# A change to a kernel

A Trainium2 kernel in raw Bass. Each change is traced through the code before it is run; then its result is given, and at the end why.

## The inputs

From the reference program:

~~~python
D_MODEL = 1024
BATCH = 1
SEQ = 512
DEPTH = 1
CHUNK = 64
BAND_CHUNKS = 9
ATTN_HEADS = 8
HEAD_DIM = 64
ATTN_WIDTH = ATTN_HEADS * HEAD_DIM
POOL_WINDOWS = (2, 4, 8, 16)
POOL_GROUPS = len(POOL_WINDOWS)
POOL_WIDTH = D_MODEL // 2
POOL_GROUP_DIM = POOL_WIDTH // POOL_GROUPS
MAX_REL_DIST = 256
N_REL = 2 * MAX_REL_DIST + 1
D_FF = 2816
CONV_WIDTH = 3
N_BRANCH = 2
IN_WIDTH = 3 * ATTN_WIDTH + POOL_WIDTH + N_BRANCH * D_MODEL
EPS = 1e-6
D_MIX = D_MODEL
GDN_HEADS = 4
GDN_DK = 128
GDN_DV = 128
GDN_CHUNK = 64
CONV_K = 4
A_LOG_MIN = 1.0
A_LOG_MAX = 8.0
DIFF_HEADS = 4
DIFF_D = 64
ROPE_THETA = 10000.0
Q_BLOCK = 128
LAMBDA_STD = 0.1
SUBLN_EPS = 1e-5
GDN_QK = GDN_HEADS * GDN_DK
GDN_V = GDN_HEADS * GDN_DV
DIFF_QK = DIFF_HEADS * 2 * DIFF_D
DIFF_V = DIFF_HEADS * 2 * DIFF_D
SPLIT_SIZES = (GDN_QK, GDN_QK, GDN_V, GDN_V, GDN_HEADS, GDN_HEADS,
               DIFF_QK, DIFF_QK, DIFF_V, DIFF_V)
D_IN_PROJ = sum(SPLIT_SIZES)
CONV_CH = 2 * GDN_QK + GDN_V
def setup_inputs(seed=0):
    out = dict(first_inputs(seed))
    for name, value in second_inputs(seed + 1).items():
        if name != "x":
            out[name + "_2"] = value
    return out
def setup_inputs(seed=0):
    import zlib
    import numpy as np
    out = dict(_drawn_inputs(seed))
    spreads = {}
    factors = {'b_gate': 8.0,
     'rel_bias': 4.597,
     'conv_b': 5.731,
     'w_norm_2': 5.555,
     'dt_bias_2': 8.0,
     'gdn_norm_w_2': 8.0,
     'q_norm_w_2': 8.0,
     'k_norm_w_2': 8.0,
     'lambda_q1_2': 6.196,
     'lambda_k1_2': 8.0,
     'subln_w_2': 8.0}
    for name, (base, spread) in spreads.items():
        noise = np.random.default_rng([zlib.crc32(name.encode()), seed]).standard_normal(out[name].shape)
        drawn = base * np.exp(spread * noise) if base else spread * noise
        out[name] = __import__('jax').numpy.asarray(drawn.astype(out[name].dtype))
    for name, factor in factors.items():
        out[name] = (out[name] * factor).astype(out[name].dtype)
    return out
~~~

## The kernel

This version passes the check below. Parts that the changes do not touch are left out, as marked.

~~~python
from contextlib import ExitStack
import concourse.bass as bass
from concourse import mybir
F32 = mybir.dt.float32
F32R = mybir.dt.float32r
ACT = mybir.ActivationFunctionType
ALU = mybir.AluOpType
AXX = mybir.AxisListType.X
P = 128
S = 512
D = 1024
KT = D // P
NT = S // P
HEADS, HD = 8, 64
PAIRS = HEADS // 2
CH = 64
GH = 4
DFF = 2816
FT = DFF // P
EPS, SUB_EPS = 1e-6, 1e-5
WINDOWS = (2, 4, 8, 16)
LEAD = 16
LAM_INIT = 0.8 - 0.6
NEG = -1e30
N_P1, N_MIX, N_WO, N_UP, N_DOWN, N_P2, N_OUT = 32, 8, 8, 2 * FT, 3 * 8, 32, 8
N_UNITS = N_P1 + N_MIX + N_WO + N_UP + N_DOWN + N_P2 + N_OUT
RING = 4
BODY = 8
C_MIXPRE, C_MIXPOST, C_FFNPRE, C_FFNPOST, C_NORM2 = 0, 8, 16, 24, 32
C_BGATE = 40
C_PSCALE = 56
C_CONV = 60
C_CONV2 = C_CONV + 4 * 2 * FT
C_GNORM = C_CONV2 + 4 * 12
C_QNORM, C_KNORM, C_SUBLN = C_GNORM + 1, C_GNORM + 2, C_GNORM + 3
N_COLS = C_GNORM + 4
(K_ID, K_UPPER, K_SAME, K_SWAP, K_NEG_T, K_STRICT_T, K_LEVEL) = range(7)
N_LEVELS = 6
N_MATS = K_LEVEL + 1 + N_LEVELS
R_ALOG, R_DT, R_LAM = 0, GH, 2 * GH
N_ROWS = R_LAM + 4 * HD
OUT_EARLY = [(k, r) for k in range(KT) for r in range(2 * GH) if r % GH < GH - 1]
OUT_LATE = [(k, r) for k in range(KT) for r in (GH - 1, 2 * GH - 1)]
class Tally:
    def __init__(self, name, sem, step=1, start=0):
        self.name, self.sem, self.step, self.n, self.per = name, sem, step, start, 0
    scope = 0
    def inc(self, ins):
        ins.then_inc(self.sem, self.step)
        self.n += self.step
        return self.now()
    def now(self):
        return self.at(self.n)
    def at(self, n):
        return (self, n, Tally.scope)
class Queue:
    def __init__(self, core, engine, sem):
        self.core, self.e, self.tally, self.seen = core, engine, sem, {}
    def on(self, *marks):
        for mark in marks:
            if mark is None:
                continue
            tally, n, scope = mark
            assert scope in (0, Tally.scope), "a mark of a loop that has ended"
            if self.seen.get((id(tally), scope), -1) >= n:
                continue
            self.seen[(id(tally), scope)] = n
            if scope:
                self.e.wait_ge(tally.sem, self.core.turn * tally.per + n)
            else:
                self.e.wait_ge(tally.sem, n)
        return self.e
    def on_apart(self, *marks):
        self.on(*marks)
        self.e.sem_inc(self.core.spare, 1)
        return self.e
    def mark(self, ins):
        return self.tally.inc(ins)
    def now(self):
        return self.tally.now()
class Core:
    def __init__(self, nc, ctx):
        self.nc, self.ctx, self.turn, self.loops, self.queues = nc, ctx, None, 0, []
        self.spare = ctx.enter_context(nc.semaphore("spare"))
    def queue(self, engine, name):
        q = Queue(self, engine, self.tally(name))
        self.queues.append(q)
        return q
    def tally(self, name, step=1, start=0):
        return Tally(name, self.ctx.enter_context(self.nc.semaphore(name)), step, start)
# ... lines 91 to 107 left out
PACE = (3, 1.7, 1.4, 1.5)
PER2 = (104, 35, 72, 19)
def build(nc, x_in, w_units, w_ba, cols_in, mats_in, rope_in, rows_in, relb_in, window_in,
          wgrp_in, out):
    ctx = ExitStack()
    with ctx:
        core = Core(nc, ctx)
        V = core.queue(nc.vector, "vector_done")
        A = core.queue(nc.scalar, "scalar_done")
        T = core.queue(nc.tensor, "tensor_done")
        G = core.queue(nc.gpsimd, "gpsimd_done")
        COMPUTE = [mybir.EngineType.PE, mybir.EngineType.Activation, mybir.EngineType.DVE,
                   mybir.EngineType.Pool]
        def sb(stack, name, shape, dt=F32):
            return stack.enter_context(nc.sbuf_tensor(name, shape, dt))
        X = sb(ctx, "X", [P, KT, S])
        h_place = nc.sbuf_base
        Hh = sb(ctx, "Hh", [P, KT, S], F32R)
        Hl = sb(ctx, "Hl", [P, KT, S], F32R)
        raw = sb(ctx, "raw", [P, RING, D])
        Wh = sb(ctx, "Wh", [P, RING, D], F32R)
        Wl = sb(ctx, "Wl", [P, RING, D], F32R)
        cols = sb(ctx, "cols", [P, N_COLS])
        ident = sb(ctx, "ident", [P, P])
        ones = sb(ctx, "ones", [P, 1])
        half = sb(ctx, "half", [P, 4 * NT])
        ssum = sb(ctx, "ssum", [P, S])
        RB = sb(ctx, "RB", [P, S])
        sq = sb(ctx, "sq", [P, 2, S])
        rstd = sb(ctx, "rstd", [P, NT])
        tmp = sb(ctx, "tmp", [P, 2, S])
        PS = ctx.enter_context(nc.psum_tensor("PS", [P, 8, S], F32))
        landed = [core.tally(f"unit_landed{s}", 16) for s in range(RING)]
        rounded = core.tally("unit_rounded")
        split = core.tally("unit_split", start=RING)
        used = core.tally("unit_used", start=RING)
        bank_free = [core.tally(f"bank{b}_free", start=1) for b in range(2)]
        nc.vector.sem_inc(split.sem, RING)
        nc.tensor.sem_inc(used.sem, RING)
        for t in bank_free:
            nc.vector.sem_inc(t.sem, 1)
        loaded_small = core.tally("small_loaded", 16)
        for dst, src in ((cols, cols_in), (ident, mats_in[:, 0, :])):
            loaded_small.inc(nc.scalar.dma_start(dst[:], src))
        loaded_x = [core.tally(f"x_loaded{n}", 16) for n in range(KT // 2)]
        for n in range(KT // 2):
            loaded_x[n].inc(nc.scalar.dma_start(X[:, 2 * n:2 * n + 2, :], x_in[:, 2 * n:2 * n + 2, :]))
        with nc.sync.Fori(0, N_UNITS // RING) as i:
            for s in range(RING):
                nc.sync.wait_ge(split.sem, i * RING + (s + 1))
                nc.sync.dma_start(raw[:, s, :], w_units[bass.ds(i * RING + s, 1)]
                                  .rearrange("a p n -> (a p) n")).then_inc(landed[s].sem, 16)
        class Dense:
            unit = 0
            ahead = 0
            group = 0
        class Norm:
            m = sum = rows = tiles = None
            sq_free, rb_read, waiting = [None, None], [None], []
        def split_unit():
            n = Dense.ahead
            Dense.ahead += 1
            s = n % RING
            rounded.inc(A.on(landed[s].at(16 * (n // RING + 1)), used.at(n + 1))
                        .activation(Wh[:, s, :], raw[:, s, :], ACT.Copy))
            split.inc(V.on(rounded.at(n + 1)).tensor_tensor(
                Wl[:, s, :], raw[:, s, :], Wh[:, s, :].bitcast(F32), ALU.subtract))
            landed[s].n = 16 * (n // RING + 1)
        def products(bank, rhs_h, rhs_l, ks, ready, first=True, last=True, fresh=True):
            n = Dense.unit
            s = n % RING
            tiles, sums = Norm.tiles, None
            Norm.tiles = None
            for j, (k, r) in enumerate(ks):
                if tiles:
                    mark, sums = next(tiles)
                    h_ready.append(mark)
                T.on(split.at(n + 1 + RING), *(ready(r) if ready else ()))
                wsl = slice(k * P, (k + 1) * P)
                for m, (a, b) in enumerate(((Wh, rhs_h), (Wh, rhs_l), (Wl, rhs_h))):
                    ins = nc.tensor.matmul(bank, a[:, s, wsl], b(r), start=first and j == 0 and m == 0,
                                           stop=last and j == len(ks) - 1 and m == 2)
                if sums:
                    sums()
                yield ins
        def unit(evac, rhs=None, ready=None, nk=KT, group=(True, True), k0=0, second=None):
            b = Dense.group % 2
            if rhs is None:
                rhs = (lambda k: Hh[:, k, :], lambda k: Hl[:, k, :])
            if Dense.ahead < N_UNITS:
                split_unit()
            if group[0]:
                T.on(bank_free[b].at(Dense.group // 2 + 1))
            bank = PS[:, b, :]
            ins = None
            if second is None:
                for ins in products(bank, *rhs, [(k, k0 + k) for k in range(nk)], ready,
                                    first=group[0], last=group[1]):
                    yield
            else:
                for ins in products(second[0], *second[1], [(k, k - 4) for k in range(4, 8)], ready):
                    yield
                for ins in products(bank, *rhs, [(k, k) for k in range(4)], ready):
                    yield
            done = used.inc(ins)
            Dense.unit += 1
            if group[1]:
                Dense.group += 1
                Norm.waiting.append(lambda: evac(bank, done, bank_free[b]))
                if Norm.rows and next(Norm.rows, Norm) is Norm:
                    Norm.rows = None
                while Norm.waiting and not Norm.rows:
                    Norm.waiting.pop(0)()
            yield
        def run(gen):
            for _ in gen:
                pass
        def finish_rms(m):
            m = V.mark(V.on(m).tensor_scalar(rstd[:], rstd[:], 1.0 / D, EPS, ALU.mult, ALU.add))
            m = G.mark(G.on(m).tensor_tensor(rstd[:], rstd[:], half[:, 0:NT], ALU.pow))
            yield
            for t in range(NT):
                ins = T.on(m).matmul(PS[:, 2, t * P:(t + 1) * P],
                                     rstd[:, t:t + 1].to_broadcast([P, P]), ident[:],
                                     start=True, stop=True)
            return T.mark(ins)
        def token_sums(src, at, ready):
            for t in range(NT):
                ins = T.on(ready).matmul(PS[:, 3, at + t:at + t + 1], src[:, t * P:(t + 1) * P],
                                         ones[:], start=True, stop=True)
            return T.mark(ins)
        def input_rows():
            m = V.mark(V.on(Norm.sum).tensor_reduce(
                rstd[:], PS[:, 3, 0:KT * NT].rearrange("p (k t) -> p t k", t=NT), AXX, ALU.add))
            m = yield from finish_rms(m)
            Norm.m = V.mark(V.on(m, *Norm.rb_read).tensor_copy(RB[:], PS[:, 2, :]))
        def square(k, ready):
            dst = sq[:, k % 2, :]
            a = A.mark(A.on(ready, Norm.sq_free[k % 2]).activation(dst, X[:, k, :], ACT.Square))
            def sums():
                Norm.sum = Norm.sq_free[k % 2] = token_sums(dst, k * NT, a)
            return sums
        def dense_input(k, col, ready):
            g = cols[:, col + k:col + k + 1]
            m = A.mark(A.on(*ready).activation(Hh[:, k, :], X[:, k, :], ACT.Copy, scale=g))
            return V.mark(V.on(m).scalar_tensor_tensor(
                out=Hl[:, k, :], in0=X[:, k, :], scalar=g, in1=Hh[:, k, :].bitcast(F32),
                op0=ALU.mult, op1=ALU.subtract))
        def add_normed(M, ready, col):
            m = token_sums(ssum, 0, ready)
            m = V.mark(V.on(m).tensor_copy(rstd[:], PS[:, 3, 0:NT]))
            chain = finish_rms(m)
            next(chain)
            try:
                next(chain)
            except StopIteration as end:
                m_r = end.value
            Norm.rb_read = [V.now(), *(t.now() for t in bank_free)]
            m_rb = A.mark(A.on(m_r, *Norm.rb_read).activation(RB[:], PS[:, 2, :], ACT.Copy))
            Norm.rb_read.append(m_rb)
            Norm.sq_free = [m_r, m_r]
            Norm.rows = input_rows()
            share = (0, 1, 0, 2, 0, 2, 0, 2)
            scaled = {}
            for k in range(KT):
                if share[k]:
                    m = G.mark(G.on(m_rb).tensor_tensor(M[:, k, :], M[:, k, :], RB[:], ALU.mult))
                    if share[k] == 2:
                        m = G.mark(G.on(m).tensor_tensor(X[:, k, :], X[:, k, :], M[:, k, :],
                                                         ALU.add))
                    scaled[k] = m
            Norm.rb_read.append(G.now())
            def tiles():
                for k in range(KT):
                    m = scaled.get(k)
                    if not share[k]:
                        m = V.mark(V.on(m_rb).tensor_tensor(M[:, k, :], M[:, k, :], PS[:, 2, :],
                                                            ALU.mult))
                    if share[k] < 2:
                        m = V.mark(V.on(m).tensor_tensor(X[:, k, :], X[:, k, :], M[:, k, :],
                                                         ALU.add))
                    yield dense_input(k, col, (m,)), square(k, m)
            Norm.tiles = tiles()
        m_small = loaded_small.now()
        V.mark(nc.vector.memset(ones[:], 1.0))
        m0 = V.mark(nc.vector.memset(half[:], -0.5))
        A.on(m0).activation(rstd[:], half[:, 0:NT], ACT.Copy)
        V.on(m_small)
        A.on(m_small)
        G.on(m0)
        def first_tiles():
            for k in range(KT):
                m = loaded_x[k // 2].now()
                if k == 4:
                    split_unit()
                yield dense_input(k, C_MIXPRE, (m,)), square(k, m)
        split_unit()
        Norm.tiles = first_tiles()
        Norm.rows = input_rows()
        h_ready = []
        T.on(m0, m_small)
        def attend(a, qt, b, Q, K, scale, bias, ready, bufs, banks):
            nk = (qt + 1) * P
            r0 = HD * a
            SBs, nmax, rsum, rinv, free = bufs
            s_ps = PS[:, banks["S"][b % 2], 0:nk]
            m_s = T.mark(T.on(*ready, free["S"][b % 2]).matmul(
                s_ps, Q[r0:r0 + HD, qt * P:(qt + 1) * P], K[r0:r0 + HD, 0:nk],
                start=True, stop=True))
            m_b = V.mark(V.on(m_s, free["P"][b % 2]).scalar_tensor_tensor(
                out=SBs[:, b % 2, 0:nk], in0=s_ps, scalar=scale, in1=bias, op0=ALU.mult, op1=ALU.add))
            free["S"][b % 2] = m_b
            m_x = V.mark(V.on(m_b).tensor_reduce(nmax[:, b:b + 1], SBs[:, b % 2, 0:nk], AXX, ALU.max,
                                                 negate=True))
            m_p = A.mark(A.on(m_x).activation(
                SBs[:, b % 2, 0:nk], SBs[:, b % 2, 0:nk], ACT.Exp, bias=nmax[:, b:b + 1], scale=1.0,
                accum_out=rsum[:, b:b + 1]))
            m_r = V.mark(V.on(m_p).reciprocal(rinv[:, b:b + 1], rsum[:, b:b + 1]))
            return m_p, m_r
        def turn_weights(qt, j, src, m_src, PTs, free, banks):
            nk = (qt + 1) * P
            bank = banks["PT"][j % 2]
            for kt in range(qt + 1):
                ins = T.on(m_src, free["PT"][j % 2]).transpose(
                    PS[:, bank, kt * P:(kt + 1) * P], src[:, kt * P:(kt + 1) * P], ident[:])
            m_read = T.mark(ins)
            m_t = A.mark(A.on(m_read, free["PTs"][j % 2]).activation(
                PTs[:, j % 2, 0:nk], PS[:, bank, 0:nk], ACT.Copy))
            free["PT"][j % 2] = m_t
            return m_read, m_t
        def apply_weights(qt, j, m_t, PTs, values, width, free, banks):
            for kt in range(qt + 1):
                ins = T.on(m_t, free["O"][j % 2]).matmul(
                    PS[:, banks["O"][j % 2], 0:width], PTs[:, j % 2, kt * P:(kt + 1) * P],
                    values(kt), start=(kt == 0), stop=(kt == qt))
            m = T.mark(ins)
            free["PTs"][j % 2] = m
            return m
        class Fill:
            gens = []
        def fill(steps):
            while steps > 0 and Fill.gens:
                try:
                    next(Fill.gens[0])
                    steps -= 1
                except StopIteration:
                    Fill.gens.pop(0)
        def fill_all():
            fill(1 << 30)
        b1 = ctx.enter_context(ExitStack())
        gates = sb(b1, "gates", [P, 16, S])
        AOh = sb(b1, "AOh", [P, 4, S], F32R)
# ... lines 360 to 367 left out
        Vt = sb(att, "Vt", [P, NT, P])
        SBs, PTs = sq, tmp
        Ot = V2[:].rearrange("p (t n) -> p t n", t=NT)
        nmax = sb(att, "nmax", [P, 8])
        rsum = sb(att, "rsum", [P, 8])
        rinv = sb(att, "rinv", [P, 8])
        U = ssum
        UW = Q2
        wgrp = sb(att, "wgrp", [P, 4, P])
        window = sb(att, "window", [P, 4, 2 * P + LEAD])
        rel_loaded = core.tally("rel_loaded", 16)
        rel_loaded.inc(G.on(loaded_x[-1].now()).dma_start(relb[:], relb_in))
        rel_loaded.inc(nc.gpsimd.dma_start(wgrp[:], wgrp_in))
        rel_loaded.inc(nc.gpsimd.dma_start(window[:], window_in))
        m_relb = G.mark(G.on(rel_loaded.now()).memset(relb[0:CH, :, S - CH:S], NEG))
        def pair_body(i):
            start = [q.now() for q in (V, A, T, G, *bank_free)]
            got = {}
            def to(name, dst):
                def evac(bank, done, freed):
                    freed.inc(V.on(done, Norm.m, *start).tensor_tensor(dst, bank, RB[:], ALU.mult))
                    got[name] = freed.now()
                return evac
            def flat(tile, idx):
                return tile[:, bass.ds(idx, 1), :].rearrange("p a n -> p (a n)")
            hr = (lambda r: (h_ready[r],))
            run(unit(to("q", Q2[:]), ready=hr))
            run(unit(to("k", K2[:]), ready=hr))
# ... lines 396 to 411 left out
            def turned(a, qt, b, m_p, m_r):
                free["P"][b % 2], m_t = turn_weights(qt, b, SBs[:, b % 2, :], m_p, PTs, free, banks)
                return (a, qt, b, m_t, m_r)
            def applied(a, qt, b, m_t, m_r):
                m = apply_weights(qt, b, m_t, PTs, lambda kt: Vt[:, kt, HD * a:HD * a + HD], HD,
                                  free, banks)
                free["O"][b % 2] = V.mark(V.on(m, m_r).tensor_scalar(
                    Ot[:, qt, HD * a:HD * a + HD], PS[:, 6 + b % 2, 0:HD], rinv[:, b:b + 1], None,
                    ALU.mult))
                return free["O"][b % 2]
# ... lines 422 to 469 left out
        def dense_loop(turns, units, groups, own, body):
            per = {q.tally: n for q, n in zip((V, A, T, G), own) if n}
            per.update({t: 16 * units // RING for t in landed})
            per.update({rounded: units, split: units, used: units})
            per.update({t: groups // 2 for t in bank_free})
            core.loop(turns, per, body, COMPUTE)
            Dense.unit += (turns - 1) * units
            Dense.ahead += (turns - 1) * units
            Dense.group += (turns - 1) * groups
# ... lines 479 to 484 left out
        def flat2(tile, idx):
            return tile[:, bass.ds(idx, 1), :].rearrange("p a n -> p (a n)")
        def split_into(dst_h, dst_l, idx, src, ready):
            m = A.mark(A.on(ready).activation(flat2(dst_h, idx), src, ACT.Copy))
            return V.mark(V.on(m).tensor_tensor(flat2(dst_l, idx), src,
                                                flat2(dst_h, idx).bitcast(F32), ALU.subtract))
        def mix_body(i):
# ... lines 492 to 498 left out
            for j in range(4):
                b = j % 2
                def evac(bank, done, freed):
                    m1 = V.mark(V.on(done, gated[2 * j + 1], last[b]).tensor_tensor(
                        tmp[:, b, :], bank, flat2(gates, i * 4 + j), ALU.mult))
                    m2 = freed.inc(V.e.tensor_tensor(
                        sq[:, b, :], PS[:, 2 + b, :], flat2(gates, i * 4 + (8 + j)), ALU.mult))
                    m3 = V.mark(V.on(m1, m2).tensor_tensor(tmp[:, b, :], tmp[:, b, :], sq[:, b, :],
                                                           ALU.add))
                    last[b] = split_into(Hh, Hl, i * 4 + j, tmp[:, b, :], m3)
                run(unit(evac, rhs=(lambda k: AOh[:, k, :], lambda k: AOl[:, k, :]),
                         second=(PS[:, 2 + b, :], (lambda k: PLh[:, k, :], lambda k: PLl[:, k, :]))))
        dense_loop(2, 4, 4, (12, 12, 0, 0), mix_body)
        ffn = ExitStack()
        def normed_out(M, groups, rhs, post_col, own, ready=None):
            def body(i):
                Norm.sum, Norm.sq_free = G.now(), [G.now(), G.now()]
                for j, ks in enumerate(groups):
                    def evac(bank, done, freed):
                        k = i * len(groups) + j
                        a = A.mark(A.on(done, Norm.sq_free[j % 2]).activation(
                            sq[:, j % 2, :], bank, ACT.Square))
                        freed.inc(A.on_apart(done).activation(
                            flat2(M, k), bank, ACT.Copy, scale=cols[:, bass.ds(post_col + k, 1)]))
                        Norm.sum = Norm.sq_free[j % 2] = G.mark(G.on(a, Norm.sum).tensor_tensor(
                            ssum[:], ssum[:], sq[:, j % 2, :], ALU.add))
                    for n, nk in enumerate(ks):
                        run(unit(evac, rhs=rhs, ready=ready, nk=nk, k0=KT * n,
                                 group=(n == 0, n == len(ks) - 1)))
            G.mark(G.on(Norm.m, V.now(), T.now()).memset(ssum[:], 0.0))
            n = len(groups)
            dense_loop(KT // n, sum(len(g) for g in groups), n, own, body)
            return G.now()
        b1.close()
        M1 = sb(ffn, "M1", [P, KT, S])
        T.on(V.now())
        A.on(V.now())
        m = normed_out(M1, [[KT]] * 4, None, C_MIXPOST, (0, 4, 0, 4))
        add_normed(M1, m, C_FFNPRE)
        h_ready = []
        ffn.close()
        ffn = ExitStack()
        Ah = sb(ffn, "Ah", [P, FT, S], F32R)
        Al = sb(ffn, "Al", [P, FT, S], F32R)
        A.on(V.now())
        ffn_up = ExitStack()
        conv = sb(ffn_up, "conv", [P, 2, 2, S])
        def up_body(first, tile0, n_units):
            start_v, start_a = V.now(), A.now()
            y_free = [None, None]
            c_free = [None, None]
            later = []
            def c4(j, tap):
                return cols[:, bass.ds(C_CONV + first * 4 + (4 * j + tap), 1)]
            def behind():
                for step in list(later):
                    later.remove(step)
                    try:
                        next(step)
                        later.append(step)
                    except StopIteration:
                        pass
            def rest(j, m, y):
                pair = j // 2 % 2
                v, c = conv[:, pair, 0, :], conv[:, pair, j % 2, :]
                for tap in (1, 0):
                    d = 2 - tap
                    m = V.mark(V.on(m).scalar_tensor_tensor(
                        out=c[:, d:], in0=y[:, 0:S - d], scalar=c4(j, tap), in1=c[:, d:],
                        op0=ALU.mult, op1=ALU.add))
                y_free[j % 2] = m
                if j % 2:
                    m = A.mark(A.on(m).activation(c, c, ACT.Gelu_apprx_tanh))
                    yield
                    m = c_free[pair] = V.mark(V.on(m).tensor_tensor(v, v, c, ALU.mult))
                    dst = flat2(Ah, tile0 + j // 2)
                    m = A.mark(A.on(m).activation(dst, v, ACT.Copy))
                    yield
                    c_free[pair] = V.mark(V.on(m).tensor_tensor(
                        flat2(Al, tile0 + j // 2), v, dst.bitcast(F32), ALU.subtract))
            for j in range(n_units):
                def evac(bank, done, freed, j=j):
                    c, y = conv[:, j // 2 % 2, j % 2, :], tmp[:, j % 2, :]
                    m = freed.inc(V.on(done, Norm.m, start_a, y_free[j % 2]).tensor_tensor(
                        y, bank, RB[:], ALU.mult))
                    behind()
                    m = A.mark(A.on_apart(m, start_v, start_a, c_free[j // 2 % 2]).activation(
                        c, y, ACT.Identity, bias=c4(j, 3), scale=c4(j, 2)))
                    later.append(rest(j, m, y))
                run(unit(evac, ready=lambda r: (h_ready[r],)))
            while later:
                behind()
        up_body(0, 0, 4)
        N_UP_TURN = 8
        dense_loop((N_UP - 4) // N_UP_TURN, N_UP_TURN, N_UP_TURN, (24, 16, 0, 0),
                   lambda i: up_body(i * N_UP_TURN + 4, i * (N_UP_TURN // 2) + 2, N_UP_TURN))
        ffn_up.close()
        M2 = nc.alloc_sbuf_tensor_at("M2", [P, KT, S], F32, offset=h_place)
        T.on(V.tally.at(V.tally.n - 24))
        m_ffn = V.now()
        A.on(m_ffn)
        m = normed_out(M2, [[KT, KT, FT - 2 * KT]] * 4,
                       (lambda k: Ah[:, k, :], lambda k: Al[:, k, :]), C_FFNPOST, (0, 4, 0, 4),
                       ready=lambda r: (m_ffn,) if r >= 2 * KT else ())
        m_out = m
        ffn.close()
        b2 = ctx.enter_context(ExitStack())
        mats = sb(b2, "mats", [P, N_MATS - 1, P])
        rope = sb(b2, "rope", [P, 3, S])
        rows = sb(b2, "rows", [P, N_ROWS])
        ba_w = sb(b2, "ba_w", [P, KT * 2 * GH])
        ba_h = sb(b2, "ba_h", [P, KT * 2 * GH], F32R)
        ba_l = sb(b2, "ba_l", [P, KT * 2 * GH], F32R)
        O = sb(b2, "O", [P, 2 * GH, S])
        ffn_done = [V.now(), A.now(), T.now(), used.at(Dense.unit + RING)]
        b2_loaded = core.tally("b2_loaded", 16)
        G.on(*ffn_done, *[t.now() for t in bank_free])
        for dst, src in ((mats, mats_in[:, 1:, :]), (rope, rope_in), (rows, rows_in)):
            b2_loaded.inc(nc.gpsimd.dma_start(dst[:], src))
        b2_loaded.inc(nc.gpsimd.dma_start(ba_w[:], w_ba.rearrange("p k n -> p (k n)")))
        def mat(k):
            return mats[:, k - 1, :]
        def over_tiles(ap):
            return ap.unsqueeze(1).to_broadcast([P, NT, P])
        def tiles(ap):
            return ap.rearrange("p (t n) -> p t n", t=NT)
        def over_cols(ap, n=P):
            return ap.unsqueeze(2).to_broadcast([P, ap.shape[1], n])
        glog = sb(b2, "glog", [P, GH, NT])
        gcum = sb(b2, "gcum", [P, GH, NT])
        beta = sb(b2, "beta", [P, GH, NT])
        beta_eg = sb(b2, "beta_eg", [P, GH, NT])
        to_end = sb(b2, "to_end", [P, GH, NT])
        chunk_decay = sb(b2, "chunk_decay", [P, GH, 2 * NT])
        small = sb(b2, "small", [P, 4, GH * NT])
        neg_lam = sb(b2, "neg_lam", [P, 1])
        subln = sb(b2, "subln", [P, 1])
        lam = sb(b2, "lam", [P, 4])
        lam_prod = sb(b2, "lam_prod", [P, 2, HD])
        ba = sb(b2, "ba", [P, 2 * GH, NT])
        add_normed(M2, m_out, C_NORM2)
        h_ready = []
        def scalars():
            lv = rows[:, R_LAM:].rearrange("p (a b d) -> p a b d", a=2, b=2)
            V.on(b2_loaded.now())
            A.on(b2_loaded.now())
            T.on(b2_loaded.now())
            m = V.mark(V.e.tensor_tensor(lam_prod[:], lv[:, :, 0, :], lv[:, :, 1, :], ALU.mult))
            m = V.mark(V.on(m).tensor_reduce(lam[:, 0:2], lam_prod[:], AXX, ALU.add))
            m = A.mark(A.on(m).activation(lam[:, 2:4], lam[:, 0:2], ACT.Exp))
            m = V.mark(V.on(m).tensor_tensor(neg_lam[:], lam[:, 3:4], lam[:, 2:3], ALU.subtract))
            m = V.mark(V.on(m).tensor_scalar(neg_lam[:], neg_lam[:], -LAM_INIT, None, ALU.add))
            V.mark(V.e.tensor_scalar(subln[:], cols[:, C_SUBLN:C_SUBLN + 1], 1.0 - LAM_INIT, None,
                                     ALU.mult))
            m = A.mark(A.e.activation(ba_h[:], ba_w[:], ACT.Copy))
            m = V.mark(V.on(m).tensor_tensor(ba_l[:], ba_w[:], ba_h[:].bitcast(F32), ALU.subtract))
            for k in range(KT):
                w = slice(2 * GH * k, 2 * GH * (k + 1))
                T.on(m, h_ready[k])
                for n, (a, b) in enumerate(((ba_h, Hh), (ba_h, Hl), (ba_l, Hh))):
                    ins = T.e.matmul(PS[0:2 * GH, 4, :], a[:, w], b[:, k, :],
                                     start=(k == 0 and n == 0), stop=(k == KT - 1 and n == 2))
            m = T.mark(ins)
            yield
            ba_rows = tmp[0:2 * GH, 0, :]
            m = V.mark(V.on(m).tensor_copy(ba_rows, PS[0:2 * GH, 4, :]))
            yield
# ... lines 666 to 670 left out
            m_ba = V.mark(V.on(m_ba, Norm.m).tensor_tensor(
                ba[:], PS[:, 5, 0:2 * GH * NT].rearrange("p (t n) -> p n t", t=NT),
                rstd[:].unsqueeze(1).to_broadcast([P, 2 * GH, NT]), ALU.mult))
            yield
            sm = [small[:, n, :].rearrange("p (h t) -> p h t", t=NT) for n in range(4)]
            m = A.mark(A.on(m_ba).activation(sm[0], ba[:, 0:GH, :], ACT.Exp, scale=-1.0))
            m = V.mark(V.on(m).tensor_scalar(sm[0], sm[0], 1.0, None, ALU.add))
            m_beta = V.mark(V.on(m).reciprocal(beta[:], sm[0]))
            m_y = V.mark(V.on(m_ba).tensor_tensor(
                sm[1], ba[:, GH:2 * GH, :], over_cols(rows[:, R_DT:R_DT + GH], NT), ALU.add))
            m = V.mark(V.on(m_y).tensor_scalar(sm[2], sm[1], -1.0, None, ALU.mult))
            m = V.mark(V.on(m).tensor_tensor(sm[2], sm[1], sm[2], ALU.max))
            m = A.mark(A.on(m).activation(sm[2], sm[2], ACT.Exp, scale=-1.0))
            m = V.mark(V.on(m).tensor_scalar(sm[2], sm[2], 1.0, None, ALU.add))
            m = A.mark(A.on(m).activation(sm[2], sm[2], ACT.Ln))
            m = V.mark(V.on(m).scalar_tensor_tensor(out=small[:, 2, :], in0=small[:, 1, :], scalar=0.0,
                                                    in1=small[:, 2, :], op0=ALU.max, op1=ALU.add))
            m2 = A.mark(A.e.activation(lam[:, 0:GH], rows[:, R_ALOG:R_ALOG + GH], ACT.Exp))
            m = V.mark(V.on(m, m2).tensor_tensor(sm[2], sm[2], over_cols(lam[:, 0:GH], NT), ALU.mult))
            m_g = V.mark(V.on(m).tensor_scalar(glog[:], sm[2], -1.0, None, ALU.mult))
            yield
            gl2 = glog[:].rearrange("p h t -> p (h t)")
            by_chunk = small[:, 2:4, :].rearrange("p a n -> p (a n)")
            m_c = V.mark(V.on(m_g).tensor_tensor(
                by_chunk.rearrange("p (n c) -> p n c", c=2), over_cols(gl2, 2),
                mat(K_SAME)[:, 0:P:CH].unsqueeze(1).to_broadcast([P, GH * NT, 2]), ALU.mult))
            n16 = GH * NT
            T.on(m_g).matmul(PS[:, 4, 0:n16], mat(K_UPPER), gl2, start=True, stop=True)
            T.e.matmul(PS[:, 4, n16:2 * n16], mat(K_SAME), gl2, start=True, stop=True)
            ins = T.on(m_c).matmul(PS[:, 4, 2 * n16:4 * n16], ones[:].to_broadcast([P, P]),
                                   by_chunk, start=True, stop=True)
            m = T.mark(ins)
            yield
            m_gc = V.mark(V.on(m).tensor_copy(gcum[:].rearrange("p h t -> p (h t)"), PS[:, 4, 0:n16]))
            m_d = V.mark(V.on(m_gc).tensor_tensor(small[:, 0, :], PS[:, 4, n16:2 * n16],
                                                  gcum[:].rearrange("p h t -> p (h t)"), ALU.subtract))
            A.mark(A.on(m_d).activation(to_end[:].rearrange("p h t -> p (h t)"), small[:, 0, :], ACT.Exp))
            A.mark(A.e.activation(chunk_decay[:].rearrange("p h t -> p (h t)"),
                                  PS[:, 4, 2 * n16:4 * n16], ACT.Exp))
            m = A.mark(A.e.activation(small[:, 1, :], gcum[:].rearrange("p h t -> p (h t)"), ACT.Exp))
            m = V.mark(V.on(m, m_beta).tensor_tensor(
                beta_eg[:].rearrange("p h t -> p (h t)"), beta[:].rearrange("p h t -> p (h t)"),
# ... lines 713 to 717 left out
        B = {n: sb(hb, "head_" + n, [P, S]) for n in names}
# ... lines 719 to 721 left out
        CQ, CK, CV = (C3[:, n, :] for n in range(3))
        Yc = sb(hb, "Yc", [P, 2, S])
        EG = ssum
# ... lines 725 to 738 left out
        B_SCAN, B_S, B_PT, B_A = 2, (3, 4), 5, (6, 7)
        def head(tile, i):
            return tile[:, bass.ds(i, 1), :].rearrange("p a n -> p (a n)")
        def row_of(scalars, bank, ready, rhs=None):
            for t in range(NT):
                ins = T.on(*ready).matmul(PS[:, bank, t * P:(t + 1) * P],
                                          scalars[:, t:t + 1].to_broadcast([P, P]),
                                          ident[:] if rhs is None else rhs, start=True, stop=True)
            return T.mark(ins)
        def per_tile(out, lhs, rhs, ready):
            for t in range(NT):
                ins = T.on(*ready).matmul(out(t), lhs(t), rhs(t), start=True, stop=True)
            return T.mark(ins)
        def tile_of(ap):
            return lambda t: ap[:, t * P:(t + 1) * P]
        def bank_tile(bank):
            return lambda t: PS[:, bank, t * P:(t + 1) * P]
        def turn_tiles(bank, src, ready):
            for t in range(NT):
                tok = slice(t * P, (t + 1) * P)
                ins = T.on(*ready).transpose(PS[:, bank, tok], src[:, tok], ident[:])
            return T.mark(ins)
        def blocks(ap, size, odd):
            return ap.rearrange("p (g two b) -> p g two b", two=2, b=size)[:, :, odd, :]
        class Head:
            def __init__(self):
                self.start = [q.now() for q in (V, A, T, G, *bank_free)]
                self.scan_done = self.diff_done = self.v_turned = None
        def conv_unit(st, i, j):
            c = C3[:, j, :]
            def tap(n):
                return cols[:, bass.ds(C_CONV2 + i * 12 + (4 * j + n), 1)]
# ... lines 771 to 777 left out
                def rest(m):
                    for n in (2, 1, 0):
                        yield
                        m = V.mark(V.on(m).scalar_tensor_tensor(
                            out=c[:, 3 - n:], in0=y[:, 0:S - 3 + n], scalar=tap(n),
                            in1=c[:, 3 - n:], op0=ALU.mult, op1=ALU.add))
                    st.y_free[j % 2] = m
                    st.convs.append(m)
# ... lines 786 to 788 left out
        def z_unit(st, branch):
            def evac(bank, done, freed):
                freed.inc(V.on(done, Norm.m, st.zs).tensor_tensor(Zr[:, branch, :], bank, RB[:],
                                                                  ALU.mult))
            return unit(evac, ready=st.h_ready)
        def qk_unit(st, name, j, col):
            def evac(bank, done, freed):
                y = Yc[:, j, :]
                run(st.taps[j])
                m = freed.inc(V.on(done, Norm.m, *st.start, st.y_free[j]).tensor_tensor(
                    y, bank, RB[:], ALU.mult))
                A.on(m, *st.start, st.diff_done, st.sq_read).activation(
                    B[name][:], y, ACT.Copy, scale=cols[:, col:col + 1])
                st.sq2[j] = A.mark(A.e.activation(sq[:, j, :], y, ACT.Square))
            return unit(evac, ready=st.h_ready)
        def v_unit(st):
            def evac(bank, done, freed):
                freed.inc(V.on(done, Norm.m, *st.start, st.v_turned).tensor_tensor(
                    B["Vd"][:], bank, RB[:], ALU.mult))
            return unit(evac, ready=st.h_ready)
        def prep(st, i, gates_too):
# ... lines 810 to 859 left out
            m = turn_tiles(B_A[0], B["LT"][:], (m_lt,))
            def level_mask(lv, read):
                return G.mark(G.on(m_lt, *read).tensor_tensor(
                    tiles(B["LmT"][:]), tiles(B["LT"][:]), over_tiles(mat(K_LEVEL + 1 + lv)),
                    ALU.mult))
# ... lines 865 to 877 left out
            for lv in range(1, N_LEVELS):
# ... lines 879 to 886 left out
                H = P // 2
# ... lines 888 to 1087 left out
            def __init__(self):
                self.gens, self.owed = [], 0.0
            def __call__(self, steps):
                for g in list(self.gens):
                    try:
                        next(g)
                    except StopIteration:
                        self.gens.remove(g)
                self.owed += steps
                fill(int(self.owed))
                self.owed -= int(self.owed)
# ... lines 1099 to 1135 left out
        def split_output(st, r):
            m = A.mark(A.on(*st.start).activation(Hh[:, r, :], O[:, r, :], ACT.Copy))
            out_ready[r] = V.mark(V.on(m, *st.start).tensor_tensor(
                Hl[:, r, :], O[:, r, :], Hh[:, r, :].bitcast(F32), ALU.subtract))
        def split_outputs(st):
            for r in range(2 * GH):
                if r % GH < GH - 1:
                    split_output(st, r)
                    yield
        def projected(blocks, final=False):
            for n, (k, r) in enumerate(blocks):
                unit_no, col = Dense.unit, n % KT
# ... lines 1148 to 1173 left out
        def next_head(i):
            stages(i + 1, i, None)
# ... lines 1176 to 1183 left out
def _units(np, w):
    k, n = w.shape
    return w.reshape(k // P, P, n // P, P).transpose(2, 1, 0, 3)
# ... lines 1187 to 1209 left out
    w_ba = np.ascontiguousarray(w2[:, n:n + 2 * GH].reshape(KT, P, 2 * GH).transpose(1, 0, 2))
    def by_part(v):
        return v.reshape(-1, P).T
# ... lines 1213 to 1215 left out
    cols = np.concatenate(
        [by_part(inp[k][0]) for k in ("norm_mix_pre", "norm_mix_post", "norm_ffn_pre",
                                      "norm_ffn_post", "w_norm_2", "b_gate", "pool_scale")]
        + [conv, conv2, by_part(inp["gdn_norm_w_2"][0])]
        + [np.concatenate([inp[k][0], inp[k][0]])[:, None] for k in ("q_norm_w_2", "k_norm_w_2")]
        + [by_part(inp["subln_w_2"][0])], axis=1)
    rows = np.concatenate([inp["a_log_2"][0], inp["dt_bias_2"][0], inp["lambda_q1_2"][0],
                           inp["lambda_k1_2"][0], inp["lambda_q2_2"][0], inp["lambda_k2_2"][0]])
    rows = np.broadcast_to(rows[None, :], (P, N_ROWS))
# ... lines 1225 to 1233 left out
    mats = [i == j, (i <= j) & same, same, (i // 64 == j // 64) & ((i % 64 + 32) % 64 == j % 64),
            np.where((i <= j) & same, 0.0, NEG), (i < j) & same]
    for lv in range(N_LEVELS):
# ... lines 1237 to 1239 left out
    mats = np.stack([m.astype(np.float32) for m in mats], axis=1)
# ... lines 1241 to 1245 left out
    rope = np.stack([np.concatenate([c, c, c, c]), np.concatenate([-s, s, -s, s]), causal], axis=1)
# ... lines 1247 to 1255 left out
def kernel(**inputs):
# ... lines 1257 to 1263 left out
    args = [nc.dram_tensor(k, v.shape, _mybir.dt.from_np(v.dtype), kind="ExternalInput").ap()
            for k, v in arrays.items()]
    out = nc.dram_tensor("out_0", (P, KT, S), _mybir.dt.float32, kind="ExternalOutput").ap()
# ... lines 1267 to 1271 left out
~~~

## The check

Each version is built for the chip and then run in the instruction-level simulator with its race detector on. The run must end, and the outputs must be finite and agree with the reference within bounds. A version can fail by a data race, a semaphore race, a deadlock, NaN or inf, wrong values, a read of memory that it has not written, or a refusal by the build. The simulator fills memory that was never written with NaN and refuses most reads of bytes that still belong to an earlier tile. The race detector takes semaphore waits and drains, with what follows from them, as order. Queue order serves between TensorE's matmuls and transposes, except in the row-tile case below; on another engine it does not order a compute instruction's write after an earlier compute instruction's read, whatever the distance. It also counts as data races, when nothing orders them, two engines on one PSUM bank and 32-partition quadrant, reads included; two matmuls from different row tiles of one tiling mode into one bank and quadrant; and two Pool instructions in which different Q7 cores both read or both write the same 16 partitions, the cores being counted from each operand's start partition. A wait on an engine's compute instruction covers its earlier compute instructions. Most reads of SBUF or PSUM bytes last written under another tensor's name are refused, padding included.

## Change 1, to the kernel above

~~~diff
--- before.py
+++ after.py
@@ -135,6 +135,13 @@
         RB = sb(ctx, "RB", [P, S])
         sq = sb(ctx, "sq", [P, 2, S])
         rstd = sb(ctx, "rstd", [P, NT])
+        rows = sb(ctx, "rows", [P, N_ROWS])
+        ba_w = sb(ctx, "ba_w", [P, KT * 2 * GH])
+        ba_h = sb(ctx, "ba_h", [P, KT * 2 * GH], F32R)
+        ba_l = sb(ctx, "ba_l", [P, KT * 2 * GH], F32R)
+        neg_lam = sb(ctx, "neg_lam", [P, 1])
+        subln = sb(ctx, "subln", [P, 1])
+        lam = sb(ctx, "lam", [P, 4])
         tmp = sb(ctx, "tmp", [P, 2, S])
         PS = ctx.enter_context(nc.psum_tensor("PS", [P, 8, S], F32))
         landed = [core.tally(f"unit_landed{s}", 16) for s in range(RING)]
@@ -161,25 +168,41 @@
             unit = 0
             ahead = 0
             group = 0
+            lazy = False
+            lo = None
         class Norm:
             m = sum = rows = tiles = None
             sq_free, rb_read, waiting = [None, None], [None], []
         def split_unit():
+            finish_split()
             n = Dense.ahead
             Dense.ahead += 1
             s = n % RING
             rounded.inc(A.on(landed[s].at(16 * (n // RING + 1)), used.at(n + 1))
                         .activation(Wh[:, s, :], raw[:, s, :], ACT.Copy))
+            landed[s].n = 16 * (n // RING + 1)
+            Dense.lo = lambda: split_lo(n)
+            if not Dense.lazy:
+                finish_split()
+        def finish_split():
+            lo, Dense.lo = Dense.lo, None
+            if lo:
+                lo()
+        def split_lo(n):
+            s = n % RING
             split.inc(V.on(rounded.at(n + 1)).tensor_tensor(
                 Wl[:, s, :], raw[:, s, :], Wh[:, s, :].bitcast(F32), ALU.subtract))
-            landed[s].n = 16 * (n // RING + 1)
         def products(bank, rhs_h, rhs_l, ks, ready, first=True, last=True, fresh=True):
             n = Dense.unit
             s = n % RING
             tiles, sums = Norm.tiles, None
             Norm.tiles = None
             for j, (k, r) in enumerate(ks):
+                if Norm.rows and j == 2 and not tiles:
+                    next(Norm.rows)
                 if tiles:
+                    if j == 4:
+                        split_unit()
                     mark, sums = next(tiles)
                     h_ready.append(mark)
                 T.on(split.at(n + 1 + RING), *(ready(r) if ready else ()))
@@ -194,7 +217,7 @@
             b = Dense.group % 2
             if rhs is None:
                 rhs = (lambda k: Hh[:, k, :], lambda k: Hl[:, k, :])
-            if Dense.ahead < N_UNITS:
+            if Dense.ahead < N_UNITS and not Norm.tiles:
                 split_unit()
             if group[0]:
                 T.on(bank_free[b].at(Dense.group // 2 + 1))
@@ -223,7 +246,7 @@
             for _ in gen:
                 pass
         def finish_rms(m):
-            m = V.mark(V.on(m).tensor_scalar(rstd[:], rstd[:], 1.0 / D, EPS, ALU.mult, ALU.add))
+            m = V.mark(V.on(m).tensor_scalar(rstd[:], PS[:, 3, 0:NT], 1.0 / D, EPS, ALU.mult, ALU.add))
             m = G.mark(G.on(m).tensor_tensor(rstd[:], rstd[:], half[:, 0:NT], ALU.pow))
             yield
             for t in range(NT):
@@ -231,21 +254,22 @@
                                      rstd[:, t:t + 1].to_broadcast([P, P]), ident[:],
                                      start=True, stop=True)
             return T.mark(ins)
-        def token_sums(src, at, ready):
+        def input_rows():
+            row = ssum[0:1, :]
+            m = V.mark(V.on(Norm.sum).tensor_copy(row, PS[0:1, 3, :]))
+            yield
             for t in range(NT):
-                ins = T.on(ready).matmul(PS[:, 3, at + t:at + t + 1], src[:, t * P:(t + 1) * P],
-                                         ones[:], start=True, stop=True)
-            return T.mark(ins)
-        def input_rows():
-            m = V.mark(V.on(Norm.sum).tensor_reduce(
-                rstd[:], PS[:, 3, 0:KT * NT].rearrange("p (k t) -> p t k", t=NT), AXX, ALU.add))
+                ins = T.on(m).matmul(PS[:, 3, t:t + 1], row[:, t * P:(t + 1) * P], ones[0:1, :],
+                                     start=True, stop=True)
+            m = T.mark(ins)
             m = yield from finish_rms(m)
             Norm.m = V.mark(V.on(m, *Norm.rb_read).tensor_copy(RB[:], PS[:, 2, :]))
         def square(k, ready):
             dst = sq[:, k % 2, :]
             a = A.mark(A.on(ready, Norm.sq_free[k % 2]).activation(dst, X[:, k, :], ACT.Square))
             def sums():
-                Norm.sum = Norm.sq_free[k % 2] = token_sums(dst, k * NT, a)
+                Norm.sum = Norm.sq_free[k % 2] = T.mark(T.on(a).matmul(
+                    PS[0:1, 3, :], ones[:], dst, start=(k == 0), stop=(k == KT - 1)))
             return sums
         def dense_input(k, col, ready):
             g = cols[:, col + k:col + k + 1]
@@ -254,9 +278,10 @@
                 out=Hl[:, k, :], in0=X[:, k, :], scalar=g, in1=Hh[:, k, :].bitcast(F32),
                 op0=ALU.mult, op1=ALU.subtract))
         def add_normed(M, ready, col):
-            m = token_sums(ssum, 0, ready)
-            m = V.mark(V.on(m).tensor_copy(rstd[:], PS[:, 3, 0:NT]))
-            chain = finish_rms(m)
+            for t in range(NT):
+                ins = T.on(ready).matmul(PS[:, 3, t:t + 1], ssum[:, t * P:(t + 1) * P], ones[:],
+                                         start=True, stop=True)
+            chain = finish_rms(T.mark(ins))
             next(chain)
             try:
                 next(chain)
@@ -298,9 +323,8 @@
         def first_tiles():
             for k in range(KT):
                 m = loaded_x[k // 2].now()
-                if k == 4:
-                    split_unit()
                 yield dense_input(k, C_MIXPRE, (m,)), square(k, m)
+        split_unit()
         split_unit()
         Norm.tiles = first_tiles()
         Norm.rows = input_rows()
@@ -379,6 +403,9 @@
         rel_loaded.inc(G.on(loaded_x[-1].now()).dma_start(relb[:], relb_in))
         rel_loaded.inc(nc.gpsimd.dma_start(wgrp[:], wgrp_in))
         rel_loaded.inc(nc.gpsimd.dma_start(window[:], window_in))
+        rows_loaded = core.tally("rows_loaded", 16)
+        rows_loaded.inc(nc.gpsimd.dma_start(rows[:], rows_in))
+        rows_loaded.inc(nc.gpsimd.dma_start(ba_w[:], w_ba.rearrange("p k n -> p (k n)")))
         m_relb = G.mark(G.on(rel_loaded.now()).memset(relb[0:CH, :, S - CH:S], NEG))
         def pair_body(i):
             start = [q.now() for q in (V, A, T, G, *bank_free)]
@@ -529,11 +556,25 @@
             n = len(groups)
             dense_loop(KT // n, sum(len(g) for g in groups), n, own, body)
             return G.now()
+        lv = rows[:, R_LAM:].rearrange("p (a b d) -> p a b d", a=2, b=2)
+        V.on(rows_loaded.now())
+        lam_prod = tmp[:, 0, 0:2 * HD].rearrange("p (a d) -> p a d", a=2)
+        m = V.mark(V.on(V.now()).tensor_tensor(lam_prod, lv[:, :, 0, :], lv[:, :, 1, :], ALU.mult))
+        m = V.mark(V.on(m).tensor_reduce(lam[:, 0:2], lam_prod, AXX, ALU.add))
+        m = A.mark(A.on(m).activation(lam[:, 2:4], lam[:, 0:2], ACT.Exp))
+        m = V.mark(V.on(m).tensor_tensor(neg_lam[:], lam[:, 3:4], lam[:, 2:3], ALU.subtract))
+        m = V.mark(V.on(m).tensor_scalar(neg_lam[:], neg_lam[:], -LAM_INIT, None, ALU.add))
+        V.mark(V.e.tensor_scalar(subln[:], cols[:, C_SUBLN:C_SUBLN + 1], 1.0 - LAM_INIT, None,
+                                 ALU.mult))
+        m = A.mark(A.on(rows_loaded.now()).activation(ba_h[:], ba_w[:], ACT.Copy))
+        m_ba_w = V.mark(V.on(m).tensor_tensor(ba_l[:], ba_w[:], ba_h[:].bitcast(F32), ALU.subtract))
         b1.close()
         M1 = sb(ffn, "M1", [P, KT, S])
-        T.on(V.now())
-        A.on(V.now())
-        m = normed_out(M1, [[KT]] * 4, None, C_MIXPOST, (0, 4, 0, 4))
+        m_mix = V.now()
+        T.on(V.tally.at(V.tally.n - 3))
+        A.on(m_mix)
+        m = normed_out(M1, [[KT]] * 4, None, C_MIXPOST, (0, 4, 0, 4),
+                       ready=lambda r: (m_mix,) if r == KT - 1 else ())
         add_normed(M1, m, C_FFNPRE)
         h_ready = []
         ffn.close()
@@ -581,6 +622,7 @@
                     c, y = conv[:, j // 2 % 2, j % 2, :], tmp[:, j % 2, :]
                     m = freed.inc(V.on(done, Norm.m, start_a, y_free[j % 2]).tensor_tensor(
                         y, bank, RB[:], ALU.mult))
+                    finish_split()
                     behind()
                     m = A.mark(A.on_apart(m, start_v, start_a, c_free[j // 2 % 2]).activation(
                         c, y, ACT.Identity, bias=c4(j, 3), scale=c4(j, 2)))
@@ -588,10 +630,12 @@
                 run(unit(evac, ready=lambda r: (h_ready[r],)))
             while later:
                 behind()
+        Dense.lazy = True
         up_body(0, 0, 4)
         N_UP_TURN = 8
         dense_loop((N_UP - 4) // N_UP_TURN, N_UP_TURN, N_UP_TURN, (24, 16, 0, 0),
                    lambda i: up_body(i * N_UP_TURN + 4, i * (N_UP_TURN // 2) + 2, N_UP_TURN))
+        Dense.lazy = False
         ffn_up.close()
         M2 = nc.alloc_sbuf_tensor_at("M2", [P, KT, S], F32, offset=h_place)
         T.on(V.tally.at(V.tally.n - 24))
@@ -605,17 +649,12 @@
         b2 = ctx.enter_context(ExitStack())
         mats = sb(b2, "mats", [P, N_MATS - 1, P])
         rope = sb(b2, "rope", [P, 3, S])
-        rows = sb(b2, "rows", [P, N_ROWS])
-        ba_w = sb(b2, "ba_w", [P, KT * 2 * GH])
-        ba_h = sb(b2, "ba_h", [P, KT * 2 * GH], F32R)
-        ba_l = sb(b2, "ba_l", [P, KT * 2 * GH], F32R)
         O = sb(b2, "O", [P, 2 * GH, S])
         ffn_done = [V.now(), A.now(), T.now(), used.at(Dense.unit + RING)]
         b2_loaded = core.tally("b2_loaded", 16)
         G.on(*ffn_done, *[t.now() for t in bank_free])
-        for dst, src in ((mats, mats_in[:, 1:, :]), (rope, rope_in), (rows, rows_in)):
+        for dst, src in ((mats, mats_in[:, 1:, :]), (rope, rope_in)):
             b2_loaded.inc(nc.gpsimd.dma_start(dst[:], src))
-        b2_loaded.inc(nc.gpsimd.dma_start(ba_w[:], w_ba.rearrange("p k n -> p (k n)")))
         def mat(k):
             return mats[:, k - 1, :]
         def over_tiles(ap):
@@ -631,27 +670,12 @@
         to_end = sb(b2, "to_end", [P, GH, NT])
         chunk_decay = sb(b2, "chunk_decay", [P, GH, 2 * NT])
         small = sb(b2, "small", [P, 4, GH * NT])
-        neg_lam = sb(b2, "neg_lam", [P, 1])
-        subln = sb(b2, "subln", [P, 1])
-        lam = sb(b2, "lam", [P, 4])
-        lam_prod = sb(b2, "lam_prod", [P, 2, HD])
         ba = sb(b2, "ba", [P, 2 * GH, NT])
         add_normed(M2, m_out, C_NORM2)
         h_ready = []
         def scalars():
-            lv = rows[:, R_LAM:].rearrange("p (a b d) -> p a b d", a=2, b=2)
-            V.on(b2_loaded.now())
-            A.on(b2_loaded.now())
-            T.on(b2_loaded.now())
-            m = V.mark(V.e.tensor_tensor(lam_prod[:], lv[:, :, 0, :], lv[:, :, 1, :], ALU.mult))
-            m = V.mark(V.on(m).tensor_reduce(lam[:, 0:2], lam_prod[:], AXX, ALU.add))
-            m = A.mark(A.on(m).activation(lam[:, 2:4], lam[:, 0:2], ACT.Exp))
-            m = V.mark(V.on(m).tensor_tensor(neg_lam[:], lam[:, 3:4], lam[:, 2:3], ALU.subtract))
-            m = V.mark(V.on(m).tensor_scalar(neg_lam[:], neg_lam[:], -LAM_INIT, None, ALU.add))
-            V.mark(V.e.tensor_scalar(subln[:], cols[:, C_SUBLN:C_SUBLN + 1], 1.0 - LAM_INIT, None,
-                                     ALU.mult))
-            m = A.mark(A.e.activation(ba_h[:], ba_w[:], ACT.Copy))
-            m = V.mark(V.on(m).tensor_tensor(ba_l[:], ba_w[:], ba_h[:].bitcast(F32), ALU.subtract))
+            m = m_ba_w
+            T.on(m)
             for k in range(KT):
                 w = slice(2 * GH * k, 2 * GH * (k + 1))
                 T.on(m, h_ready[k])
@@ -689,6 +713,9 @@
             m = V.mark(V.on(m, m2).tensor_tensor(sm[2], sm[2], over_cols(lam[:, 0:GH], NT), ALU.mult))
             m_g = V.mark(V.on(m).tensor_scalar(glog[:], sm[2], -1.0, None, ALU.mult))
             yield
+            V.on(b2_loaded.now())
+            A.on(b2_loaded.now())
+            T.on(b2_loaded.now())
             gl2 = glog[:].rearrange("p h t -> p (h t)")
             by_chunk = small[:, 2:4, :].rearrange("p a n -> p (a n)")
             m_c = V.mark(V.on(m_g).tensor_tensor(
~~~

### Trace

1. The hunks in order.
 - `rows`, `ba_w`, `ba_h`, `ba_l`, `neg_lam`, `subln`, `lam` move from `b2` to `ctx`, before `tmp`.
 - `split_unit` is cut into a ScalarE half and a VectorE half, `split_lo`, deferred while `Dense.lazy` is set.
 - `products` advances `Norm.rows` at j == 2 and splits at j == 4 of a tiles unit; `unit` then skips its own split.
 - `finish_rms` reads `PS[:, 3, 0:NT]` directly.
 - `input_rows` and `square` accumulate a [1, 512] row in bank 3, copy it to `ssum[0:1, :]` and turn it into columns.
 - `add_normed` drops its copy; `first_tiles` loses its split; a second `split_unit()` comes first.
 - `rows_loaded` (two DMAs) is new.
 - The lambda and `ba_h`/`ba_l` work moves between the mix loop and `b1.close()`, with `T.on(n - 3)` and a ready on r == 7.
 - `up_body` calls `finish_split()`; lazy is switched on around it.
 - `scalars` loses its first block, and the `b2_loaded` waits move later.

2. Space. Does the FFN phase still fit? `X`, `Hh`, `Hl`, `raw`, `Wh`, `Wl` are 6 × 16384 = 98304 bytes. `cols` has 288 columns, 1152; `ident` 512, `ones` 4, `half` 64, `ssum` 2048, `RB` 2048, `sq` 4096, `rstd` 16, `tmp` 4096. That makes 112340. `Ah` and `Al` add 90112 and `conv` 8192: 210644. The moved tensors add 1056 + 3·256 + 4 + 4 + 16 = 1848, giving 212492. The Trainium skill's SBUF page gives about 208 KiB usable, about 212,800 bytes, so about 300 remain. Rounding each small tensor up to 32 bytes adds 116, and about 200 remain. It fits, narrowly; any further builder reservation is not visible. `b2` becomes smaller by `lam_prod`.

3. Row sums. For k = 0..7, `PS[0:1, 3, :]` gets `ones[:]` (K=128, M=1) times `dst`, with start at k == 0 and stop at k == 7. Could anything clear those bits midway? The interleaved products write bank 0 or 1, and the zero region is one bank by the Trainium skill's PSUM page. `V.on(Norm.sum)` waits for the k = 7 mark before the copy. The K=1 matmuls wait on that copy, so bank 3 changes hands in order both ways. All four share one row tile, and the VectorE copy stands between them and the K=128 ones. `finish_rms` reads bank 3 after `T.mark(ins)`.

4. Is `ones[0:1, :]` with `row[:, t*P:(t+1)*P]` legal? Stationary [1,128], moving [1,1], output [128,1]: contraction 1, both operands starting at partition 0. `ones` is covered by `T.on(m0, m_small)`, since m0 follows its memset on VectorE. Only partition 0 of `ssum` is read, and the copy wrote it.

5. `ssum` reuse. In `add_normed` TensorE reads `ssum`; the row copy waits a later TensorE mark. The next memset waits `T.now()`, which covers the K=1 reads. `U` and `EG` alias `ssum`; their writers are left out, but any that waits on a later `done` or on `Norm.m` follows these reads.

6. Bank 3 and `rstd` in `add_normed`. VectorE reads bank 3, GpSimd computes pow on its mark, TensorE waits on GpSimd for bank 2; so the k = 0 row sum comes after the read. The overwrite of `rstd` in `input_rows` waits for a later TensorE mark than the broadcast that read it. Bank 2's readers precede the second broadcast: ScalarE's through m_rb, VectorE's by its own later marks.

7. Generator steps. `input_rows` now has two yields. The unit with tiles ends with the first `next`, the copy. The second unit reaches j == 2 with local `tiles` None: second `next`, stopping in `finish_rms`. Its end gives the third, which returns the default, so `Norm.rows` is None and both evacuations run. No StopIteration escapes in `products`.

8. Split counts. Start: ahead = 2, unit 0; j == 4 makes it 3, as before. In later tiles units ahead is unit + 2 at j == 0, so `split.at(n + 1 + RING)` is already issued. A split of index n+2 waits `used.at(n + 3)`, with start 4 that is n − 1 finished units, already behind. No cycle arises.

9. Lazy halves. In `up_body` unit n issues the ScalarE half of n+2 and leaves `split_lo` pending until its evacuation, or the next `split_unit`. Unit n+1 needs index n+1 only. For the first two units, unit 2's `split_unit` finishes the first half, and the evacuation finishes the second. In the loop all eight evacuations run in the body, so nothing is pending at the edge and `split` rises by 8. `raw` is refilled only after `split`.

10. The lambda block. `lam_prod` lies in `tmp[:, 0, 0:128]`. Are the mix loop's ScalarE reads of `tmp` over? `V.on(V.now())` waits for the last subtract of `split_into`, which waited for ScalarE. `V.on(rows_loaded.now())` waits for 32, the full count of both DMAs. Each dependent step has its mark wait. The later `tmp` write in `up_body` follows a `done` of TensorE, which waited past the reduce.

11. `T.on(V.tally.at(V.tally.n - 3))`: is part of mix left uncovered? The block has six marks: product, reduce, subtract, add, `subln`, `ba_l`. So n − 3 is the subtract, after every mix mark. `A.on(m_mix)` covers VectorE's reads of `gates` before `M1` overwrites them.

12. Moved operands in `scalars`. `T.on(m_ba_w)` covers `ba_l` and, through VectorE's wait, `ba_h`. `rows` is read by VectorE and ScalarE, both past `rows_loaded`. The second write of `lam` by ScalarE follows VectorE results later than the subtract that read it.

13. The `b2_loaded` waits now come just before `mat(K_SAME)`, the first printed use of `mats`. Could `rope` or `mats` be read earlier? `prep`, `diff`, `stages` and part of `scalars` are left out, so this cannot be settled. Printed level masks follow `m_lt`, downstream of the gates.

14. Weighing: no printed line gives a fault. The riskiest access is the row copy with the K=1 matmuls back into bank 3, closed by `V.on(Norm.sum)` and `T.on(m)`. Remaining doubts are the about 200 to 300 bytes of space and the later `b2_loaded` waits. The forecast is a pass.

Verdict before the run: it passes the check (chance of passing: 76 in 100).

### Result

The version passed the check.

## Why change 1 passed

A near version deadlocked:

~~~text
DeadlockException: Deadlock detected!
simulate(): machine quiescent with 41 timeline(s) still parked — deadlock:
  core 0 I-7141: parked on SemWait { wait: SyncWait { sync_type: semaphore, id: 110, ant_name: Some("unit_split"), wait_mode: sem_ge_imm, wait_value: Some(160), wait_reg: None }, receive_overhead_ns: 29 }
  core 0 I-7148: parked on SemWait { wait: SyncWait { sync_type: semaphore, id: 103, ant_name: Some("tensor_done"), wait_mode: sem_ge_imm, wait_value: Some(447), wait_reg: None }, receive_overhead_ns: 7 }
[cut]
~~~

From that version to this one:

~~~diff
--- before.py
+++ after.py
@@ -175,4 +175,5 @@
             sq_free, rb_read, waiting = [None, None], [None], []
         def split_unit():
+            finish_split()
             n = Dense.ahead
             Dense.ahead += 1
~~~

The fragile place is the deferred VectorE half under `Dense.lazy`. In `up_body(0, 0, 4)` the first unit still has `Norm.rows` pending, so its evacuation, which would call `finish_split()`, sits in `Norm.waiting`. The second unit then calls `split_unit()`, and `Dense.lo = lambda: split_lo(n)` would overwrite the pending half. The opening `finish_split()` in `split_unit` emits that half first. The code decides this: one `split.inc` for every unit.

The near version differs only in that line. One `split_lo` is dropped, so one `Wl` unit is not written and one increment of `unit_split` is lost. `N_UNITS` is 32 + 8 + 8 + 44 + 24 + 32 + 8 = 156, and the tally starts at 4, so it ends at 159. The message shows `unit_split` awaited at 160, which is `split.at(n + 1 + RING)` for n = 155, the last unit. Earlier waits pass because splits run two units ahead and a later increment stands in for the missing one. The park on `tensor_done` at 447 is likely downstream; the message does not name its cause. Wrong values from the missing `Wl` half are likely too, but not run.

On a chip. No chip run of this version is shown, and a pass in the simulator leaves that open.

The trace in hindsight. Step 9 decided it: "`split_unit` finishes the first half, and the evacuation finishes the second" names the effect of the opening `finish_split()` for the one unit with a late evacuation, the first. It does not say the half would otherwise be overwritten, and step 14 ranks the bank 3 row copy as riskier. One false remark, in step 2: "`b2` becomes smaller by `lam_prod`". `b2` loses `lam_prod` (512 bytes) and the seven moved tensors (1848), 2360 in all; only the total with both stacks shrinks by 512. The sums 212492 and 116 recount correctly, as do the six marks of step 11. The pass settles the space doubt, since the version was built, and, for the simulator, the `b2_loaded` doubt of step 13, which rested on left-out lines, as did the `U` and `EG` part of step 5.

To carry over. When a change defers half of a step into a single pending slot, check that the slot is emptied before each refill, above all where the usual consumer is itself queued; a lost increment may park only the last wait if producers run ahead.
